# A change to a kernel

A Trainium2 kernel in raw Bass. Each change is traced through the code before it is run; then its result is given, and at the end why.

## The inputs

From the reference program:

~~~python
D_MODEL = 1024
BATCH = 1
SEQ = 1024
DEPTH = 1
DEC_BATCH = 1
DEC_SEQ = 32
PAST_LEN = 256
CHUNK = 64
N_HEADS_A = 16
N_KV_A = 2
HEAD_DIM_A = 64
GROUP_A = N_HEADS_A // N_KV_A
WINDOW = 128
WINDOW_CHUNKS = WINDOW // CHUNK
KV_WIN = min(WINDOW, PAST_LEN)
N_HEADS_B = 4
DQK_B = 128
DV_B = 256
D_FF = 2816
CONV_W = 3
LN_EPS = 1e-5
ALPHA = (2 * DEPTH) ** 0.25
BETA = (8 * DEPTH) ** -0.25
Q_A = N_HEADS_A * HEAD_DIM_A
KV_A_W = N_KV_A * HEAD_DIM_A
QK_B = N_HEADS_B * DQK_B
V_B = N_HEADS_B * DV_B
Z_PARTS = (Q_A, KV_A_W, KV_A_W, QK_B, QK_B, V_B, N_HEADS_B, N_HEADS_B, V_B, D_MODEL, D_MODEL)
Z_WIDTH = int(sum(Z_PARTS))
Z_OFFSETS = tuple(int(v) for v in np.cumsum(Z_PARTS)[:-1])
kernel_name = 'streaming_swa_mlstm_convffn_hybrid_step'
~~~

The reference program's inputs, by name, type and shape:

~~~text
x_prompt: float32 [1, 1024, 1024]
x_sample: float32 [1, 32, 1024]
cache_attn_k: float32 [1, 1, 128, 2, 64]
cache_attn_v: float32 [1, 1, 128, 2, 64]
state_mlstm_C: float32 [1, 1, 4, 256, 128]
state_mlstm_n: float32 [1, 1, 4, 128]
state_mlstm_m: float32 [1, 1, 4]
state_ffn_conv: float32 [1, 1, 2, 5632]
c_prompt: float32 [1, 1024]
c_sample: float32 [1, 1024]
w_ada: float32 [1, 1024, 6144]
b_ada: float32 [1, 6144]
w_in: float32 [1, 1024, 6408]
b_igate: float32 [1, 4]
b_fgate: float32 [1, 4]
attn_sinks: float32 [1, 16]
mlstm_norm_w: float32 [1, 1024]
w_proj_a: float32 [1, 1024, 1024]
w_proj_b: float32 [1, 1024, 1024]
w_out: float32 [1, 1024, 1024]
ln1_w: float32 [1, 1024]
ln1_b: float32 [1, 1024]
w_up: float32 [1, 1024, 5632]
b_up: float32 [1, 5632]
conv_w: float32 [1, 3, 5632]
conv_b: float32 [1, 5632]
w_down: float32 [1, 2816, 1024]
ln2_w: float32 [1, 1024]
ln2_b: float32 [1, 1024]
~~~

## The kernel

This version passes the check below. Parts that the changes do not touch are left out, as marked.

~~~python
from contextlib import ExitStack
import numpy as np
import concourse.bass as bass
from concourse import mybir
F32 = mybir.dt.float32
F32R = mybir.dt.float32r
ALU = mybir.AluOpType
ACT = mybir.ActivationFunctionType
AX = mybir.AxisListType
P = 128
D = 1024
KT = D // P
TP, TS = 1024, 32
T = TP + TS
NT = 3
NW = T // NT
CH = 64
NCH = TP // CH
BAND = 3 * CH
WIN = 128
HB, DV = 4, 256
LC = 128
NLC = TP // LC
UT = 5632 // P
FG = UT // 4
UW = T + 4
CW = UW - 2
ALPHA = 2.0 ** 0.25
EPS = 1e-5
KB_SCALE = 128.0 ** -0.5
P_ATT = 11
P_ML = P_ATT + NCH + 1
PPC = 3
P_PA = P_ML + 3 * KT
P_PB = P_PA + KT
P_OUT = P_PB + KT
P_FFN = P_OUT + KT
N_SPILL = P_PA - P_ATT
Q_O, Q_GB, Q_GA = 17, 25, 33
C_BADA, C_L1W, C_L1B, C_L2W, C_L2B, C_NW, C_C, C_SINK, C_BI, C_BF, C_M0, C_S4 = 0, 48, 56, 64, 72, 80, 88, 104, 112, 113, 114, 115
N_SMALL = 118
N_ADAT = 4 * 8
FF = 5632 // P // 4
NSLOT = 3
TAIL = 3
def ffn_panels():
    order = [("u", 0, i) for i in range(4)]
    for j in range(1, FF - TAIL + 1):
        order += [("u", j, 0), ("u", j, 1), ("d", j - 1, 0), ("u", j, 2), ("u", j, 3), ("d", j - 1, 1)]
    order += [("u", j, i) for j in range(FF - TAIL + 1, FF) for i in range(4)]
    return order + [("d", j, s) for j in range(FF - TAIL, FF) for s in range(2)]
PANEL = {key: P_FFN + q for q, key in enumerate(ffn_panels())}
N_PANEL = P_FFN + len(PANEL)
WO_PANELS = range(P_OUT + 2, P_OUT + KT)
TAIL_PANELS = range(N_PANEL - 2 * TAIL + NSLOT, N_PANEL)
RING = [p for p in range(N_PANEL) if p not in WO_PANELS and p not in TAIL_PANELS]
SLOT = {p: r % NSLOT for r, p in enumerate(RING)}
def bank_fills():
    order = [("o", 0, n) for n in range(NT)]
    for n in range(NT):
        for m in range(1, KT):
            order.append(("o", m, n))
            if m == 2 and n:
                order += [("s", 0, n - 1), ("q", 0, n - 1)]
    order += [("u", 0, 0, 0), ("s", 0, 2), ("q", 0, 2), ("u", 0, 0, 1)]
    order += [("u", 0, i, n) for i in (1, 2) for n in (0, 1)]
    order += [("u", 0, i, 2) for i in range(3)] + [("u", 0, 3, n) for n in range(NT)]
    for j in range(1, FF):
        for h in range(2):
            order += [("u", j, i, n) for i in (2 * h, 2 * h + 1) for n in range(NT)]
            if j <= FF - TAIL:
                order += [("d", j - 1, m, n) for m in range(4 * h, 4 * h + 4) for n in range(NT)]
    for n in range(NT):
        for m in range(KT):
            order.append(("t", m, n))
            if m == 2 and n:
                order += [("s", 1, n - 1), ("q", 1, n - 1)]
    order += [("s", 1, 2), ("q", 1, 2)]
    return order
FILLS = bank_fills()
BANK = {key: (g % 8, g // 8) for g, key in enumerate(FILLS)}
def rank(ln, m, n):
    if ln == 0:
        return n if m == 0 else NT + n * (KT - 1) + m - 1
    return KT * NT + n * KT + m
BRANCH_ORDER = tuple((s[0], int(s[1])) for s in "a0 a1 g2 y0 g3 a2 g4 y1 a3 g5 y2 y3 a4 g6 y4 y5 a5 g7 y6 y7 a6 a7".split())
def ml_part(c):
    if isinstance(c, int) and c >= NLC - 2:
        return PPC * (NLC - 2) + 2 * (c - NLC + 2), (0, 3, 6, 9, 12)
    return c * PPC, ((6, 9, 12, 15, 18) if isinstance(c, int) and c == 0 else (0, 5, 9, 14, 18))
def wait(eng, sem, v):
    if isinstance(v, int) and v <= 0:
        return
    eng.wait_ge(sem, v)
def build(nc, io):
    ctx = ExitStack()
    with ctx:
        W0 = 1152
        RAW_B, WHL_B = 2 * D * 4, NSLOT * 2 * D * 4
        A_B = 2 * KT * T * 4
        C_B = KT * T * 4
# ... lines 102 to 108 left out
        place = {"end": 0}
        def at(name, shape, off, dt=F32):
            n = int(np.prod(shape[1:])) * 4
            place["end"] = off + n
            return nc.alloc_sbuf_tensor_at(name, shape, dt, offset=off)
        def after(name, shape, dt=F32):
            return at(name, shape, (place["end"] + 31) // 32 * 32, dt)
        raw = at("w_raw", [P, 2, D], o_raw)
        whl = at("w_hilo", [P, NSLOT, 2, D], o_whl, F32R)
        XA = at("x_hilo_a", [P, 2, KT, T], o_A, F32R)
        XB = at("x_hilo_b", [P, 2, KT, T], o_B, F32R)
        XC = at("x_c", [P, KT, T], o_C)
        ST = at("stage", [P, 4, UW], o_S)
# ... lines 122 to 174 left out
        hh = after("h_tok", [P, HB, DV])
        hn = at("hn_tok", [P, HB, DV], place["end"])
        dn = after("den", [P, 2])
        bst = after("bn_st", [P, HB, 6])
        mv = after("mean_var", [P, HB, 2])
        rstd = after("rstd", [P, HB])
        hT = after("hn_feat", [P, KT, LC])
        assert place["end"] <= o_rows, (place["end"], o_rows)
        rowI = ST[0:HB, 2, 0:T]
        rowF = ST[0:HB, 3, 0:T]
        fa = at("ffn_act", [P, 2, 2, 2, T], o_B, F32R)
        ub = after("u_rows", [P, 4, UW])
        fc = after("ffn_consts", [P, FG, 4, 8])
        cs = after("conv_out", [P, FG, 4, 4])
        lsum = after("ln_sums", [P, 2, T])
        assert place["end"] <= o_C
        wo = at("w_out_hilo", [P, KT - 2, 2, D], o_B, F32R)
        assert place["end"] <= o_B + 16 * T + 16 * UW + 16 * T
        wt = at("w_tail_hilo", [P, len(TAIL_PANELS), 2, D], o_A, F32R)
        ft = after("ffn_act_tail", [P, 2, 2, T], F32R)
        acc = ctx.enter_context(nc.psum_tensor("acc", [P, NT, 512], F32))
        px = ctx.enter_context(nc.psum_tensor("px", [P, 5, 512], F32))
        def sem(name):
            return ctx.enter_context(nc.semaphore(name))
        raw_in = [sem("raw_in0"), sem("raw_in1")]
        raw_used, w_hi, w_ready = sem("raw_used"), sem("w_hi"), sem("w_ready")
        acc_ready = [sem(f"acc_ready{n}") for n in range(NT)]
        acc_free = [sem(f"acc_free{n}") for n in range(NT)]
        small_in, c_in, x_in = sem("small_in"), sem("c_in"), [sem(f"x_in{i}") for i in range(KT)]
# ... lines 204 to 230 left out
        u_rdy, cv_a, cv_d, gl_rdy, pr_rdy, fa_hi, fa_lo = (sem(n) for n in ("u_rdy", "cv_a", "cv_d", "gl_rdy", "pr_rdy", "fa_hi", "fa_lo"))
        y_rdy, y_out, cs_out = sem("y_rdy"), sem("y_out"), sem("cs_out")
        block = ctx.enter_context(nc.Block())
        def hslot(q):
            return ST[:, 1 + q % 6 // 3, (q % 3) * NW:(q % 3 + 1) * NW]
        def sqslot(q):
            return ST[:, 3, (q % 2) * NW:(q % 2 + 1) * NW]
        def bank(key):
            b = BANK[key][0]
            return acc[:, b, 0:NW] if b < NT else px[:, b - NT, 0:NW]
        def ready(key):
            b, r = BANK[key]
            return bk_ready[b], r + 1
        def weights(p):
            return wo[:, p - WO_PANELS[0], :, :] if p in WO_PANELS else wt[:, p - TAIL_PANELS[0], :, :] if p in TAIL_PANELS else whl[:, SLOT[p], :, :]
        adaT_tmp = at("adaT_tmp", [P, 2, D], o_S + 8192)[:, :, :]
        def yb_stage(m):
            return (ST[:, 0, 0:T], ST[:, 1, 0:T]) if m % 2 == 0 else (XC[:, KT - 2, :], XC[:, KT - 1, :])
        def pieces(n):
            a, b = n * NW, (n + 1) * NW
            return [(a, b, 0)] if b <= TP else [(a, TP, 0), (TP, b, 1)]
        @block.sync
        def _(sp):
            def panel(p):
                wait(sp, raw_used, p - 1)
                sp.dma_start(raw[:, p % 2, :], io["w_panels"][p]).then_inc(raw_in[p % 2], 16)
            def adaT_load(q):
                wait(sp, adaT_used, q - 3)
                sp.dma_start(adaT[:, q % 4, :], io["w_adaT"][q]).then_inc(adaT_in[q % 4], 16)
# ... lines 260 to 284 left out
        def _(pool):
            def split(p):
# ... lines 287 to 290 left out
                elif p in TAIL_PANELS:
                    pool.wait_ge(*ready(("u", FG - 1, 3, NT - 1)))
                elif p >= NSLOT:
                    used = RING[RING.index(p) - NSLOT]
# ... lines 295 to 301 left out
                to = weights(p)
                nc.gpsimd.tensor_copy(to[:, 0, :], raw[:, s, :]).then_inc(w_hi, 1)
                pool.wait_ge(w_hi, p + 1)
                nc.gpsimd.tensor_tensor(to[:, 1, :], raw[:, s, :], to[:, 0, :].bitcast(F32), ALU.subtract).then_inc(w_ready, 1)
                pool.wait_ge(w_ready, p + 1)
                pool.sem_inc(raw_used, 1)
            def h2_low(n, k):
                q = n * KT + k
                cols = slice(n * NW, (n + 1) * NW)
                pool.wait_ge(h2_hi, q + 1)
                nc.gpsimd.tensor_tensor(XA[:, 1, k, cols], hslot(q), XA[:, 0, k, cols].bitcast(F32), ALU.subtract).then_inc(h2_lo, 1)
            for p in range(P_FFN + 2):
                split(p)
# ... lines 315 to 322 left out
        def _(pe):
            mm = nc.tensor.matmul
            def gemm_half(p, slot, n, half, rhs):
                if n == 0 and half == 0:
                    pe.wait_ge(w_ready, p + 1)
                if half == 0:
                    wait(pe, acc_free[n], p)
                for k in range(half * KT // 2, (half + 1) * KT // 2):
                    for j, (wi, xi) in enumerate(((0, 0), (0, 1), (1, 0))):
                        last = mm(acc[:, n, 0:NW], whl[:, slot, wi, k * P:(k + 1) * P], rhs[:, xi, k, n * NW:(n + 1) * NW],
                                  start=(k == 0 and j == 0), stop=(k == KT - 1 and j == 2))
                if half == 1:
                    last.then_inc(acc_ready[n], 1)
            def gemm(p, slot, n, rhs):
                for half in range(2):
                    gemm_half(p, slot, n, half, rhs)
# ... lines 339 to 379 left out
            def att_scores(c, a, par, g, w, kb):
                if g == 0:
                    pe.wait_ge(st_rdy, c + 1)
                wait(pe, s_used, a)
                if g == 0:
                    if w > kb:
                        nc.tensor.transpose(px[0:w - kb, 0, 384:512], vs[:, par, 0:w - kb], ident[:, :])
                    nc.tensor.transpose(px[0:kb, 1, 384:512], vs[:, par, w - kb:w], ident[:, :])
                for j in range(4):
                    last = mm(px[:, j // 2, (j % 2) * BAND:(j % 2) * BAND + w], qs[:, par, 4 * g + j, :], ks[:, par, g, 0:w],
                              start=True, stop=True, skip_group_check=True)
                last.then_inc(s_rdy, 1)
            def att_transpose(a, g, w, kb):
                pe.wait_ge(pn_rdy, a + 1)
                wait(pe, pt_rdy, a)
                for j in range(4):
                    if w > kb:
                        nc.tensor.transpose(px[0:w - kb, 2, j * P:(j + 1) * P], pb[:, g, j, 0:w - kb], ident[:, :])
                    last = nc.tensor.transpose(px[0:kb, 3, j * P:(j + 1) * P], pb[:, g, j, w - kb:w], ident[:, :])
                last.then_inc(tr_rdy, 1)
            def att_values(a, par, g, w, kb):
                pe.wait_ge(pt_rdy, a + 1)
                wait(pe, o_used, a)
                outs = [px[64 * e:64 * e + 64, 4, 0:4 * CH] for e in range(2)]
                if w > kb:
                    for e in range(2):
                        mm(outs[e], vt[0:w - kb, par, 0, g * 64:g * 64 + 64], pta[0:w - kb, :, 64 * e:64 * e + 64],
                           start=True, stop=False, skip_group_check=True)
                for e in range(2):
                    last = mm(outs[e], vt[0:kb, par, 1, g * 64:g * 64 + 64], ptb[0:kb, :, 64 * e:64 * e + 64],
                              start=(w == kb), stop=True, skip_group_check=True)
                last.then_inc(pv_rdy, 1)
# ... lines 412 to 442 left out
            for c in range(NLC + 1):
                L = LC if c < NLC else TS
# ... lines 445 to 450 left out
            def ml_unit(c, r, par, h, L):
# ... lines 452 to 456 left out
                def share(n):
                    for i in part[:n]:
                        b = i // 6
                        slot = SLOT[P_ML + b + q0]
                        gemm_half(q0 + (P_ML + b), slot, *divmod(i % 6, 2), XA)
                    del part[:n]
# ... lines 463 to 468 left out
                tok = slice(c * LC, c * LC + L) if isinstance(c, int) else bass.ds(c * LC, L)
                mm(px[:, 0, P:P + L], sel[:, h, :], rowR[:, tok], start=True, stop=True).then_inc(sr_rdy, 1)
                wait(pe, kv_rdy, u)
                nc.tensor.transpose(px[0:L, 1, 0:P], z[:, h, 0:L], ident[:, :])
# ... lines 473 to 480 left out
                mm(px[0:L, 2, 0:DV + 1], qg[:, 0:L], st, start=False, stop=True)
                mm(px[:, 3, 0:DV + 1], kw[0:L, :], va[0:L, :], start=True, stop=True).then_inc(nu_rdy, 1)
                share(1)
                if not (isinstance(c, int) and c == 0) and h in (1, 2):
                    ml_turn(c - 1, h - 1, LC)
                share(2)
            def ml_turn(c, b, L):
                if b == 0:
                    pe.wait_ge(hn_rdy, c + 1)
                wait(pe, ht_cp, c * 2 + b)
                for j in range(4):
                    last = nc.tensor.transpose(px[:, 4, j * P:j * P + L], hn[0:L, 2 * b + j // 2, (j % 2) * P:(j % 2) * P + P],
                                               ident[0:L, 0:L])
                last.then_inc(ht_rdy, 1)
# ... lines 495 to 506 left out
            def panels8(p0, rhs, first=0):
                for i in range(first, KT // 2):
                    for s in range(2):
                        for n in range(NT):
                            gemm(i * 2 + p0 + s, SLOT[i * 2 + p0 + s], n, rhs)
            def gemm_first(p, rhs, ready):
                pe.wait_ge(w_ready, p + 1)
                for k in range(KT):
                    pe.wait_ge(ready, k + 1)
                    for j, (wi, xi) in enumerate(((0, 0), (0, 1), (1, 0))):
                        for n in range(NT):
                            if k == 0 and j == 0:
                                pe.wait_ge(acc_free[n], p)
                            last = mm(acc[:, n, 0:NW], whl[:, SLOT[p], wi, k * P:(k + 1) * P], rhs[:, xi, k, n * NW:(n + 1) * NW],
                                      start=(k == 0 and j == 0), stop=(k == KT - 1 and j == 2))
                            if k == KT - 1 and j == 2:
                                last.then_inc(acc_ready[n], 1)
# ... lines 524 to 535 left out
            filled = iter(FILLS)
            def fill(key):
                assert next(filled) == key, key
                b, r = BANK[key]
                if r:
                    pe.wait_ge(bk_free[b], r)
                elif b < NT:
                    pe.wait_ge(acc_free[b], P_OUT)
                return bank(key)
            def out_tile(m, n):
                to, w = fill(("o", m, n)), weights(P_OUT + m)
                if n == 0:
                    pe.wait_ge(w_ready, P_OUT + m + 1)
                for k in range(KT):
                    for j, (wi, xi) in enumerate(((0, 0), (0, 1), (1, 0))):
                        last = mm(to, w[:, wi, k * P:(k + 1) * P], XA[:, xi, k, n * NW:(n + 1) * NW],
                                  start=(k == 0 and j == 0), stop=(k == KT - 1 and j == 2))
                last.then_inc(ready(("o", m, n))[0], 1)
            def ln_means(ln, n):
                cols = slice(n * NW, (n + 1) * NW)
                count = (KT - 1) * (NT * ln + n + 1)
                to = fill(("s", ln, n))
                pe.wait_ge(s1_add, count)
                mm(to, ones[:, :], lsum[:, 0, cols], start=True, stop=True).then_inc(ready(("s", ln, n))[0], 1)
                to = fill(("q", ln, n))
                pe.wait_ge(sq_used, count)
                mm(to, ones[:, :], lsum[:, 1, cols], start=True, stop=True).then_inc(ready(("q", ln, n))[0], 1)
            def up(j, i, n):
                p = PANEL["u", j, i]
                to, w = fill(("u", j, i, n)), weights(p)
                if n == 0:
                    pe.wait_ge(w_ready, p + 1)
                for k in range(KT):
                    if j == 0 and i == 0:
                        pe.wait_ge(h2_lo, KT * n + k + 1)
                    for q, (wi, xi) in enumerate(((0, 0), (0, 1), (1, 0))):
                        last = mm(to, w[:, wi, k * P:(k + 1) * P], XA[:, xi, k, n * NW:(n + 1) * NW],
                                  start=(k == 0 and q == 0), stop=(k == KT - 1 and q == 2))
                last.then_inc(ready(("u", j, i, n))[0], 1)
            def down_part(to, j, m, n, first, last):
                w = weights(PANEL["d", j, m // 4])
                act = ft[:, :, :, :] if j == FG - 1 else fa[:, j % 2, :, :, :]
                for k in range(2):
                    col = ((m % 4) * 2 + k) * P
                    for q, (wi, xi) in enumerate(((0, 0), (0, 1), (1, 0))):
                        done = mm(to, w[:, wi, col:col + P], act[:, xi, k, n * NW:(n + 1) * NW],
                                  start=(first and k == 0 and q == 0), stop=(last and k == 1 and q == 2))
                return done
            def down(j, m, n):
                to = fill(("d", j, m, n))
                if n == 0 and m == 0:
                    pe.wait_ge(fa_lo, j * 2 + 2)
                if n == 0 and m % 4 == 0:
                    pe.wait_ge(w_ready, PANEL["d", j, m // 4] + 1)
                down_part(to, j, m, n, True, True).then_inc(ready(("d", j, m, n))[0], 1)
            def down_last(to, m, n, groups):
                for j in groups:
                    if n == 0 and m == 0:
                        pe.wait_ge(fa_lo, j * 2 + 2)
                    if n == 0 and m % 4 == 0:
                        pe.wait_ge(w_ready, PANEL["d", j, m // 4] + 1)
                    done = down_part(to, j, m, n, j == FG - TAIL, j == FG - 1)
                if groups[-1] == FG - 1:
                    done.then_inc(ready(("t", m, n))[0], 1)
            first = [fill(("o", 0, n)) for n in range(NT)]
            pe.wait_ge(w_ready, P_OUT + 1)
            w = weights(P_OUT)
            for k in range(KT):
                pe.wait_ge(mg_lo, k + 1)
                for j, (wi, xi) in enumerate(((0, 0), (0, 1), (1, 0))):
                    for n in range(NT):
                        last = mm(first[n], w[:, wi, k * P:(k + 1) * P], XA[:, xi, k, n * NW:(n + 1) * NW],
                                  start=(k == 0 and j == 0), stop=(k == KT - 1 and j == 2))
                        if k == KT - 1 and j == 2:
# ... lines 610 to 618 left out
            for i in (1, 2):
                for n in range(2):
                    up(0, i, n)
            for i in range(3):
                up(0, i, 2)
            for n in range(NT):
                up(0, 3, n)
            for j in range(1, FG):
                for h in range(2):
                    for i in (2 * h, 2 * h + 1):
                        for n in range(NT):
                            up(j, i, n)
                    if j <= FG - TAIL:
                        for m in range(4 * h, 4 * h + 4):
                            for n in range(NT):
                                down(j - 1, m, n)
            open_banks = [fill(("t", m, 0)) for m in range(KT)]
            for m in range(KT):
                down_last(open_banks[m], m, 0, range(FG - TAIL, FG - 1))
            for m in range(KT):
                down_last(open_banks[m], m, 0, range(FG - 1, FG))
            for n in range(1, NT):
                for m in range(KT):
                    down_last(fill(("t", m, n)), m, n, range(FG - TAIL, FG))
                    if m == 2:
                        ln_means(1, n - 1)
            ln_means(1, 2)
            assert next(filled, None) is None
        @block.scalar
        def _(act):
            A = nc.scalar.activation
# ... lines 650 to 654 left out
            for m in range(KT + 1):
# ... lines 656 to 659 left out
                if m >= 1:
                    act.wait_ge(h_tmp, m)
                    A(XA[:, 0, m - 1, :], ST[:, (m - 1) % 4, 0:T], ACT.Copy).then_inc(h_hi, 1)
            act.wait_ge(ada_col, KT)
            act.dma_start(alibi[:, :, :], io["alibi"]).then_inc(kv_in, 16)
            act.dma_start(kk[:, :, TP:TP + WIN], io["k_cache"]).then_inc(kv_in, 16)
            act.dma_start(vv[:, TP:TP + WIN], io["v_cache"]).then_inc(kv_in, 16)
            def take(M, n, dsts, src=acc):
                act.wait_ge(acc_ready[n], M + 1)
                for dst, a, b in dsts:
                    last = A(dst, src[:, n, a:b], ACT.Copy)
                last.then_inc(acc_free[n], 1)
                return last
            def q_evac(m):
                for n in range(NT):
                    dst = XC[:, m, n * NW:(n + 1) * NW] if isinstance(m, int) else \
                        XC[:, bass.ds(m, 1), n * NW:(n + 1) * NW].rearrange("p o w -> p (o w)")
                    take(m, n, [(dst, 0, NW)], px if isinstance(m, int) and m == 1 else acc)
# ... lines 678 to 708 left out
            def att_exp(a, g, w):
                act.wait_ge(mx_rdy, a + 1)
                for j in range(4):
                    A(pb[:, g, j, 0:w], pb[:, g, j, 0:w], ACT.Exp, bias=nmx[:, g, j:j + 1], accum_out=rsum[:, g, j:j + 1])
                A(esk[:, g, :], esk[:, g, :], ACT.Exp).then_inc(ex_rdy, 1)
            def att_ptake(a, w, kb):
                act.wait_ge(tr_rdy, a + 1)
                wait(act, pv_rdy, a)
                if w > kb:
                    A(pta[0:w - kb, :, :], px[0:w - kb, 2, :].rearrange("p (j q) -> p j q", j=4), ACT.Copy)
                A(ptb[0:kb, :, :], px[0:kb, 3, :].rearrange("p (j q) -> p j q", j=4), ACT.Copy).then_inc(pt_rdy, 1)
            def spill_take(M, n, slot):
                act.wait_ge(acc_ready[n], M + 1)
                A(ST[:, slot, n * NW:(n + 1) * NW], acc[:, n, 0:NW], ACT.Copy).then_inc(acc_free[n], 1)
            def spill_free(slot, rounds):
                wait(act, sp_out[slot], rounds * 16)
            def spill_store(q, slot):
                act.drain().then_inc(sp_cp, 1)
                act.wait_ge(sp_cp, q + 1)
                act.dma_start(io["zs"][bass.ds(q, 1), :, :].rearrange("o p n -> p (o n)"), ST[:, slot, 0:T]).then_inc(sp_out[slot], 16)
            def att_chunk(c, r, par, w, wp, kbp, wn):
                kb = TS if isinstance(c, int) and c == NCH else CH
# ... lines 731 to 778 left out
            def load_chunk(c, par, L):
                tok = slice(c * LC, c * LC + L) if isinstance(c, int) else bass.ds(c * LC, L)
                act.dma_start(zc[:, par, :, 0:L], io["zs"][1:17, :, tok].rearrange("q p t -> p q t")).then_inc(zc_in[par], 16)
# ... lines 782 to 798 left out
            for c in range(NLC + 1):
                L = LC if c < NLC else TS
# ... lines 801 to 803 left out
            def ya_round(n):
                act.wait_ge(acc_ready[n], P_PA)
                for k in range(KT):
                    A(XA[:, 0, k, n * NW:(n + 1) * NW], XC[:, k, n * NW:(n + 1) * NW], ACT.Copy).then_inc(ya_hi, 1)
# ... lines 808 to 836 left out
            def ml_turn(c, b, L):
                act.wait_ge(ht_rdy, c * 2 + b + 1)
                if b == 0:
                    wait(act, hs_out, c * 16)
                A(hT[:, 4 * b:4 * b + 4, 0:L], px[:, 4, :].rearrange("p (j q) -> p j q", j=4)[:, :, 0:L], ACT.Copy).then_inc(ht_cp, 1)
                if b == 1:
                    act.wait_ge(ht_cp, c * 2 + 2)
                    tok = slice(c * LC, c * LC + L) if isinstance(c, int) else bass.ds(c * LC, L)
                    act.dma_start(io["hs"][:, :, tok].rearrange("j p t -> p j t"), hT[:, :, 0:L]).then_inc(hs_out, 16)
# ... lines 846 to 858 left out
            def load_gate(q0, m, s, used):
                wait(act, gt_used, used)
                act.dma_start(ST[:, 2 + s, 0:T], io["zs"][q0 + m]).then_inc(gt_in[s], 16)
            ya_round(1)
            act.wait_ge(sp_out[0], 16 * (Q_GA // 2 + 1))
# ... lines 864 to 867 left out
            for m in range(2):
                act.wait_ge(gt_in[m], 16)
                A(ST[:, 2 + m, 0:T], ST[:, 2 + m, 0:T], ACT.Sigmoid).then_inc(gt_rdy, 1)
            for b in range(2):
                ml_turn(NLC, b, TS)
            act.wait_ge(e_done, 4 * NLC + 4)
            act.dma_start(io["c_out"].rearrange("s p h v -> p s h v"), cst[:, :, :, :]).then_inc(st_out, 16)
            act.dma_start(io["m_out"][0], rowM[:, TP - 1:TP]).then_inc(st_out, 16)
            act.dma_start(io["m_out"][1], rowM[:, T - 1:T]).then_inc(st_out, 16)
            act.wait_ge(sp_out[0], 16 * ((N_SPILL + 1) // 2))
# ... lines 878 to 880 left out
            def load_yb(m):
                wait(act, yb_lo, m - 1)
                act.dma_start(yb_stage(m)[0], io["zs"][Q_O + m]).then_inc(og_in[m % 2], 16)
                act.dma_start(yb_stage(m)[1], io["hs"][m]).then_inc(hn_in[m % 2], 16)
# ... lines 885 to 887 left out
            for kind, m in BRANCH_ORDER:
                if kind == "a":
                    if m >= 2:
                        act.wait_ge(gt_in[m % 2], 16 * (m // 2 + 1))
                        A(ST[:, 2 + m % 2, 0:T], ST[:, 2 + m % 2, 0:T], ACT.Sigmoid).then_inc(gt_rdy, 1)
                elif kind == "g":
                    load_gate(Q_GA, m, m % 2, m - 1)
# ... lines 895 to 903 left out
            for m in range(KT):
                act.wait_ge(gt_in[m % 2], 16 * (4 + m // 2 + 1))
                A(ST[:, 2 + m % 2, 0:T], ST[:, 2 + m % 2, 0:T], ACT.Sigmoid).then_inc(gt_rdy, 1)
                act.wait_ge(mg_rdy, m + 1)
                act.dma_start(XC[:, m, :], io["x"][:, m, :]).then_inc(x_in[m], 16)
                A(XA[:, 0, m, :], ST[:, 0, 0:T], ACT.Copy).then_inc(mg_hi, 1)
                if m + 2 < KT:
                    load_gate(Q_GB, m + 2, m % 2, KT + m + 1)
            act.dma_start(fc[:, :, :, :], io["ffn_consts"]).then_inc(fc_in, 16)
            def ln_square(ln, m, n):
                cols = slice(n * NW, (n + 1) * NW)
                act.wait_ge(r_rdy, rank(ln, m, n) + 1)
                q = (KT - 1) * (NT * ln + n) + m - 1
                if m:
                    wait(act, sq_used, q - 1)
                A(sqslot(q) if m else lsum[:, 1, cols], XC[:, m, cols], ACT.Square).then_inc(ln_sq, 1)
            def ln_mean(ln, n):
                act.wait_ge(*ready(("s", ln, n)))
                A(ln_c[:, n % 2, :], bank(("s", ln, n)), ACT.Copy)
                A(ln_r[:, n % 2, :], bank(("s", ln, n)), ACT.Square).then_inc(bk_free[BANK["s", ln, n][0]], 1)
                act.drain().then_inc(ln_mc, 1)
            def ln_sqrt(ln, n):
                act.wait_ge(ln_v, NT * ln + n + 1)
                A(ln_r[:, n % 2, :], ln_x[:, :], ACT.Sqrt).then_inc(ln_s, 1)
            def h2_high(n, k):
                q = n * KT + k
                act.wait_ge(ln_t, n * KT // 2 + k // 2 + 1)
                wait(act, h2_lo, q - 5)
                for a, b, s in pieces(n):
                    A(hslot(q)[:, a - n * NW:b - n * NW], XC[:, k, a:b], ACT.Identity, scale=der[:, s, k:k + 1],
                      bias=der[:, 2 + s, k:k + 1])
                for a, b, s in pieces(n):
                    last = A(XA[:, 0, k, a:b], XC[:, k, a:b], ACT.Identity, scale=der[:, s, k:k + 1], bias=der[:, 2 + s, k:k + 1])
                last.then_inc(h2_hi, 1)
            def up_take(j, i, n):
                if n == 0:
                    wait(act, cv_d, j * 4 + i - 3)
                    A(ub[:, i, TP + 2:TP + 4], fc[:, j, i, 5:7], ACT.Copy)
                act.wait_ge(*ready(("u", j, i, n)))
                src = bank(("u", j, i, n))
                for a, b, s in pieces(n):
                    last = A(ub[:, i, 2 + a + 2 * s:2 + b + 2 * s], src[:, a - n * NW:b - n * NW], ACT.Identity,
                             bias=fc[:, j, i, 0:1])
                last.then_inc(bk_free[BANK["u", j, i, n][0]], 1)
            def up_tap(j, i):
                act.drain().then_inc(u_rdy, 1)
                wait(act, fa_lo, j * 2)
                A(ST[:, i, 0:CW], ub[:, i, 2:UW], ACT.Identity, scale=fc[:, j, i, 3:4], bias=fc[:, j, i, 4:5]).then_inc(cv_a, 1)
            def ffn_gelu(j, i):
                act.wait_ge(cv_d, j * 4 + i + 1)
                A(ST[:, i, 0:CW], ST[:, i, 0:CW], ACT.Gelu_apprx_tanh).then_inc(gl_rdy, 1)
            def ffn_round(j, t):
                act.wait_ge(pr_rdy, j * 2 + t + 1)
                to = ft[:, 0, t, :] if j == FG - 1 else fa[:, j % 2, 0, t, :]
                A(to[:, 0:TP], ST[:, t, 0:TP], ACT.Copy)
                A(to[:, TP:T], ST[:, t, TP + 2:CW], ACT.Copy).then_inc(fa_hi, 1)
            for n in range(NT):
                ln_square(0, 0, n)
            for m in range(1, KT):
                ln_square(0, m, 0)
            for n in range(1, NT):
                ln_square(0, 1, n)
                ln_square(0, 2, n)
# ... lines 967 to 976 left out
            for q, (i, n) in enumerate(((0, 0), (0, 1), (1, 0), (1, 1))):
                up_take(0, i, n)
                h2_high(2, 2 * q)
                h2_high(2, 2 * q + 1)
            up_take(0, 2, 0)
            up_take(0, 2, 1)
            for i in range(3):
                up_take(0, i, 2)
                up_tap(0, i)
            for j in range(FG):
                for i in range(3 if j == 0 else 0, 4):
                    for n in range(NT):
                        up_take(j, i, n)
                    up_tap(j, i)
                ffn_gelu(j, 2)
                ffn_gelu(j, 3)
                ffn_round(j, 0)
                ffn_round(j, 1)
            act.wait_ge(cs_out, 1)
            act.dma_start(io["cs_out"], cs[:, :, :, :]).then_inc(cs_out, 16)
            def ln_scale(n, i):
                cols = slice(n * NW, (n + 1) * NW)
                act.wait_ge(ln_t, (NT + n) * KT // 2 + i + 1)
                for k in (2 * i, 2 * i + 1):
                    last = A(XC[:, k, cols], XC[:, k, cols], ACT.Identity, scale=small[:, C_L2W + k:C_L2W + k + 1],
                             bias=small[:, C_L2B + k:C_L2B + k + 1])
                last.then_inc(y_rdy, 1)
            for m in range(KT):
# ... lines 1005 to 1020 left out
        def _(dve):
            V = nc.vector
# ... lines 1023 to 1031 left out
            def h_low(k):
                dve.wait_ge(h_hi, k + 1)
                V.tensor_tensor(XA[:, 1, k, :], ST[:, k % 4, 0:T], XA[:, 0, k, :].bitcast(F32), ALU.subtract).then_inc(h_lo, 1)
            for m in range(KT):
                dve.wait_ge(ada_col, m + 1)
# ... lines 1037 to 1049 left out
            def ada_four(m):
                for i in range(4):
                    dve.wait_ge(adaT_in[i], (m + 1) * 16)
                    for s in range(2):
                        V.tensor_tensor_reduce(adaT_tmp[:, s, :], adaT[:, i, :], sbc[:, s, :], 1.0, 0.0, ALU.mult, ALU.add,
                                                      ast[:, i, s:s + 1])
                    dve.drain().then_inc(adaT_used, 1)
                at4 = slice(16 + 4 * m, 20 + 4 * m) if isinstance(m, int) else bass.ds(m * 4 + 16, 4)
                bt4 = slice(C_BADA + 16 + 4 * m, C_BADA + 20 + 4 * m) if isinstance(m, int) else bass.ds(m * 4 + (C_BADA + 16), 4)
                V.tensor_tensor(modf[:, at4, :], ast[:, :, :], small[:, bt4].unsqueeze(2).to_broadcast([P, 4, 2]), ALU.add)
                dve.drain()
# ... lines 1061 to 1095 left out
            def alo(c, w):
                return 0 if isinstance(c, int) and c == NCH else BAND - w
            def att_norm(a, g, w):
                dve.wait_ge(ex_rdy, a + 1)
                V.tensor_tensor(rden[:, :], rsum[:, g, :], esk[:, g, :], ALU.add)
                dve.drain()
                V.reciprocal(rden[:, :], rden[:, :])
                dve.drain()
                V.tensor_tensor(pb[:, g, :, 0:w], pb[:, g, :, 0:w], rden[:, :].unsqueeze(2).to_broadcast([P, 4, w]), ALU.mult)\
                 .then_inc(pn_rdy, 1)
            def att_take(c, a, g):
                dve.wait_ge(pv_rdy, a + 1)
                n = TS if isinstance(c, int) and c == NCH else CH
                tok = slice(c * CH, c * CH + n) if isinstance(c, int) else bass.ds(c * CH, n)
                V.tensor_copy(XC[:, 4 * g:4 * g + 4, tok], px[:, 4, 0:4 * CH].rearrange("p (j q) -> p j q", j=4)[:, :, 0:n])\
                 .then_inc(o_used, 1)
            def att_chunk(c, par, w, wp):
                kb = TS if isinstance(c, int) and c == NCH else CH
                att_max(c, c * 2, par, 0, w, kb)
                if wp:
                    att_take(c - 1, c * 2 - 1, 1)
                att_norm(c * 2, 0, w)
                att_max(c, c * 2 + 1, par, 1, w, kb)
                att_take(c, c * 2, 0)
                att_norm(c * 2 + 1, 1, w)
# ... lines 1121 to 1165 left out
            def ya_low(n):
                cols = slice(n * NW, (n + 1) * NW)
                for k in range(KT):
                    dve.wait_ge(ya_hi, n * KT + k + 1)
                    V.tensor_tensor(XA[:, 1, k, cols], XC[:, k, cols], XA[:, 0, k, cols].bitcast(F32), ALU.subtract)\
                     .then_inc(ya_lo, 1)
            def ml_unit(c, par, h, L):
                u = c * 4 + h
                ci = c if isinstance(c, int) else None
                def col(t, n=L):
                    return t[0:n, c, h:h + 1] if ci is not None else \
                        t[0:n, bass.ds(c, 1), h:h + 1].rearrange("p a b -> p (a b)")
                dve.wait_ge(sr_rdy, u + 1)
                V.tensor_copy(rs[:, 0:L], px[:, 0, P:P + L])
                dve.drain()
                V.scalar_tensor_tensor(wd[0:L, 0:L], rs[0:L, 0:L], col(at_c), cmask[0:L, 0:L], ALU.add, ALU.add).then_inc(d_rdy, 1)
                dve.wait_ge(wg_rdy, u + 1)
                V.scalar_tensor_tensor(pt[0:L, 0:L], px[0:L, 0, 0:L], KB_SCALE, wd[0:L, 0:L], ALU.mult, ALU.mult)
# ... lines 1184 to 1206 left out
            def ml_norm(c, L):
                dve.wait_ge(sd_rdy, c + 1)
                wait(dve, ht_rdy, c * 2)
                V.reciprocal(rstd[0:L, :], rstd[0:L, :])
                dve.drain()
                for h in range(HB):
                    last = V.tensor_scalar(hn[0:L, h, :], hh[0:L, h, :], mv[0:L, h, 0:1], rstd[0:L, h:h + 1],
                                           ALU.subtract, ALU.mult)
                dve.drain().then_inc(hn_rdy, 1)
# ... lines 1216 to 1228 left out
            for kind, m in BRANCH_ORDER:
# ... lines 1230 to 1238 left out
                elif kind == "y":
# ... lines 1240 to 1243 left out
                    dve.wait_ge(yb_hi, m + 1)
                    V.tensor_tensor(XB[:, 1, m, :], og, XB[:, 0, m, :].bitcast(F32), ALU.subtract).then_inc(yb_lo, 1)
            for m in range(KT):
                dve.wait_ge(gt_rdy, KT + m + 1)
# ... lines 1248 to 1251 left out
                dve.drain().then_inc(gt_used, 1)
                V.tensor_tensor(ST[:, 0, 0:T], ST[:, 0, 0:T], XC[:, m, :], ALU.add).then_inc(mg_rdy, 1)
                dve.wait_ge(mg_hi, m + 1)
                V.tensor_tensor(XA[:, 1, m, :], ST[:, 0, 0:T], XA[:, 0, m, :].bitcast(F32), ALU.subtract).then_inc(mg_lo, 1)
                dve.drain()
            def out_take(m, n):
                if n == 0 or m:
                    dve.wait_ge(x_in[m], 32)
                dve.wait_ge(*ready(("o", m, n)))
                src = bank(("o", m, n))
                for a, b, s in pieces(n):
                    last = V.scalar_tensor_tensor(XC[:, m, a:b], src[:, a - n * NW:b - n * NW], mod[:, 2, m, s:s + 1], XC[:, m, a:b],
                                                  ALU.mult, ALU.add)
                last.then_inc(bk_free[BANK["o", m, n][0]], 1)
                dve.drain().then_inc(r_rdy, 1)
            def ln_add_square(ln, m, n):
                cols = slice(n * NW, (n + 1) * NW)
                dve.wait_ge(ln_sq, rank(ln, m, n) + 1)
                q = (KT - 1) * (NT * ln + n) + m - 1
                V.tensor_tensor(lsum[:, 1, cols], lsum[:, 1, cols], sqslot(q), ALU.add).then_inc(sq_used, 1)
            def ln_var(ln, n):
                dve.wait_ge(ln_mc, NT * ln + n + 1)
                dve.wait_ge(*ready(("q", ln, n)))
                V.tensor_tensor(ln_x[:, :], bank(("q", ln, n)), ln_r[:, n % 2, :], ALU.subtract).then_inc(bk_free[BANK["q", ln, n][0]], 1)
                dve.drain()
                V.tensor_scalar(ln_x[:, :], ln_x[:, :], 0.0, EPS if ln else EPS / ALPHA ** 2, ALU.max, ALU.add)
                dve.drain()
                V.reciprocal(ln_x[:, :], ln_x[:, :]).then_inc(ln_v, 1)
            def ln_shift(ln, n):
                dve.wait_ge(ln_s, NT * ln + n + 1)
                V.scalar_tensor_tensor(ln_c[:, n % 2, :], ln_c[:, n % 2, :], -1.0, ln_r[:, n % 2, :], ALU.mult, ALU.mult)
                dve.drain()
            def ln_pair(n, k):
                pair = XC[:, k:k + 2, n * NW:(n + 1) * NW]
                V.tensor_tensor(pair, pair, ln_r[:, n % 2:n % 2 + 1, :].to_broadcast([P, 2, NW]), ALU.mult)
                dve.drain()
                V.tensor_tensor(pair, pair, ln_c[:, n % 2:n % 2 + 1, :].to_broadcast([P, 2, NW]), ALU.add).then_inc(ln_t, 1)
            def ln_add(ln, m, n):
                cols = slice(n * NW, (n + 1) * NW)
                V.tensor_tensor(lsum[:, 0, cols], XC[:, 0, cols] if m == 1 else lsum[:, 0, cols], XC[:, m, cols], ALU.add).then_inc(s1_add, 1)
# ... lines 1292 to 1309 left out
            ln_var(0, 2)
            ln_shift(0, 2)
            for k in range(0, KT, 2):
                ln_pair(2, k)
            dve.wait_ge(h2_hi, NT * KT)
            dve.drain()
            for k in range(KT):
                V.tensor_scalar(XC[:, k, :], XC[:, k, :], der[:, 4, k:k + 1], der[:, 5, k:k + 1], ALU.mult, ALU.add)
            def conv_first(j, i):
                dve.wait_ge(u_rdy, j * 4 + i + 1)
                V.tensor_copy(cs[:, j, i, 0:2], ub[:, i, TP:TP + 2])
                V.tensor_copy(cs[:, j, i, 2:4], ub[:, i, UW - 2:UW])
                dve.wait_ge(cv_a, j * 4 + i + 1)
                V.scalar_tensor_tensor(ST[:, i, 0:CW], ub[:, i, 0:CW], fc[:, j, i, 1:2], ST[:, i, 0:CW], ALU.mult, ALU.add)
            def conv_second(j, i):
                V.scalar_tensor_tensor(ST[:, i, 0:CW], ub[:, i, 1:CW + 1], fc[:, j, i, 2:3], ST[:, i, 0:CW], ALU.mult, ALU.add)\
                 .then_inc(cv_d, 1)
            def ffn_conv(j, i):
                conv_first(j, i)
                dve.drain()
                conv_second(j, i)
            def ffn_prod(j, t):
                dve.wait_ge(gl_rdy, j * 2 + t + 1)
                V.tensor_tensor(ST[:, t, 0:CW], ST[:, t, 0:CW], ST[:, 2 + t, 0:CW], ALU.mult).then_inc(pr_rdy, 1)
            def ffn_low(j, t):
                dve.wait_ge(fa_hi, j * 2 + t + 1)
                to = ft[:, :, t, :] if j == FG - 1 else fa[:, j % 2, :, t, :]
                V.tensor_tensor(to[:, 1, 0:TP], ST[:, t, 0:TP], to[:, 0, 0:TP].bitcast(F32), ALU.subtract)
                V.tensor_tensor(to[:, 1, TP:T], ST[:, t, TP + 2:CW], to[:, 0, TP:T].bitcast(F32), ALU.subtract).then_inc(fa_lo, 1)
            def down_take(key):
                m, n = key[-2:]
                dve.wait_ge(*ready(key))
                src = bank(key)
                for a, b, s in pieces(n):
                    last = V.scalar_tensor_tensor(XC[:, m, a:b], src[:, a - n * NW:b - n * NW], mod[:, 5, m, s:s + 1], XC[:, m, a:b],
                                                  ALU.mult, ALU.add)
                last.then_inc(bk_free[BANK[key][0]], 1)
                if key[0] == "t":
                    dve.drain().then_inc(r_rdy, 1)
            def down_row(j, m):
                for n in range(NT):
                    down_take(("d", j, m, n))
            dve.wait_ge(u_rdy, 1)
            V.memset(ub[:, :, 0:2], 0.0)
            dve.drain()
            for i in range(4):
                ffn_conv(0, i)
            for t in range(2):
                ffn_prod(0, t)
            for t in range(2):
                ffn_low(0, t)
            for j in range(1, FG - TAIL + 1):
                ffn_conv(j, 0)
                down_row(j - 1, 0)
                conv_first(j, 1)
# ... lines 1365 to 1368 left out
                down_row(j - 1, 3)
                ffn_conv(j, 2)
                down_row(j - 1, 4)
                conv_first(j, 3)
                down_row(j - 1, 5)
                dve.drain()
                conv_second(j, 3)
                down_row(j - 1, 6)
                ffn_prod(j, 0)
                down_row(j - 1, 7)
                ffn_prod(j, 1)
                ffn_low(j, 0)
                ffn_low(j, 1)
            for j in range(FG - TAIL + 1, FG):
                for i in range(4):
                    ffn_conv(j, i)
                for t in range(2):
                    ffn_prod(j, t)
                for t in range(2):
                    ffn_low(j, t)
            dve.drain().then_inc(cs_out, 1)
            for n in range(NT):
                for m in range(KT):
                    down_take(("t", m, n))
                    if m:
                        ln_add(1, m, n)
                    if m > 1:
                        ln_add_square(1, m - 1, n)
                    elif n and m == 0:
                        ln_add_square(1, KT - 1, n - 1)
# ... lines 1399 to 1410 left out
IN_SHAPES = {
# ... lines 1412 to 1416 left out
OUT_SHAPES = {
# ... lines 1418 to 1420 left out
def tiles(w):
    n = w.shape[1] // P
    return w.reshape(KT, P, n, P).transpose(2, 1, 0, 3).reshape(n, P, D)
def kernel(**inputs):
# ... lines 1425 to 1435 left out
    def up4(j):
        return [up[2 * j], up[2 * j + 1], up[UT // 2 + 2 * j], up[UT // 2 + 2 * j + 1]]
# ... lines 1438 to 1443 left out
    def cols(v):
        return v.reshape(-1, P).T
# ... lines 1446 to 1488 left out
    for name, shape in IN_SHAPES.items():
        feed[f"in_{name}"] = np.ascontiguousarray(arrays[name].reshape(shape), dtype=f)
        io[name] = nc.dram_tensor(f"in_{name}", shape, F32, kind="ExternalInput").ap()
    for name, shape in OUT_SHAPES.items():
        io[name] = nc.dram_tensor(f"out_{name}", shape, F32, kind="ExternalOutput").ap()
    io["zs"] = nc.dram_tensor("z_spill", (N_SPILL, P, T), F32, kind="Internal").ap()
    io["hs"] = nc.dram_tensor("h_spill", (KT, P, T), F32, kind="Internal").ap()
# ... lines 1496 to 1510 left out
~~~

## The check

Each version is built for the chip and then run in the instruction-level simulator with its race detector on. The run must end, and the outputs must be finite and agree with the reference within bounds. A version can fail by a data race, a semaphore race, a deadlock, NaN or inf, wrong values, a read of memory that it has not written, or a refusal by the build. The simulator fills memory that was never written with NaN and refuses most reads of bytes that still belong to an earlier tile.

## Change 1, to the kernel above

~~~diff
--- before.py
+++ after.py
@@ -43,11 +43,13 @@
 FF = 5632 // P // 4
 NSLOT = 3
 TAIL = 3
+def up_order(j):
+    return (0, 2, 1, 3) if j == FF - 1 else (0, 1, 2, 3)
 def ffn_panels():
     order = [("u", 0, i) for i in range(4)]
     for j in range(1, FF - TAIL + 1):
         order += [("u", j, 0), ("u", j, 1), ("d", j - 1, 0), ("u", j, 2), ("u", j, 3), ("d", j - 1, 1)]
-    order += [("u", j, i) for j in range(FF - TAIL + 1, FF) for i in range(4)]
+    order += [("u", j, i) for j in range(FF - TAIL + 1, FF) for i in up_order(j)]
     return order + [("d", j, s) for j in range(FF - TAIL, FF) for s in range(2)]
 PANEL = {key: P_FFN + q for q, key in enumerate(ffn_panels())}
 N_PANEL = P_FFN + len(PANEL)
@@ -67,7 +69,7 @@
     order += [("u", 0, i, 2) for i in range(3)] + [("u", 0, 3, n) for n in range(NT)]
     for j in range(1, FF):
         for h in range(2):
-            order += [("u", j, i, n) for i in (2 * h, 2 * h + 1) for n in range(NT)]
+            order += [("u", j, i, n) for i in up_order(j)[2 * h:2 * h + 2] for n in range(NT)]
             if j <= FF - TAIL:
                 order += [("d", j - 1, m, n) for m in range(4 * h, 4 * h + 4) for n in range(NT)]
     for n in range(NT):
@@ -625,18 +627,20 @@
                 up(0, 3, n)
             for j in range(1, FG):
                 for h in range(2):
-                    for i in (2 * h, 2 * h + 1):
+                    for i in up_order(j)[2 * h:2 * h + 2]:
                         for n in range(NT):
                             up(j, i, n)
                     if j <= FG - TAIL:
                         for m in range(4 * h, 4 * h + 4):
                             for n in range(NT):
                                 down(j - 1, m, n)
-            open_banks = [fill(("t", m, 0)) for m in range(KT)]
-            for m in range(KT):
+            open_banks = [fill(("t", m, 0)) for m in range(6)]
+            for m in range(6):
                 down_last(open_banks[m], m, 0, range(FG - TAIL, FG - 1))
-            for m in range(KT):
+            for m in range(6):
                 down_last(open_banks[m], m, 0, range(FG - 1, FG))
+            for m in range(6, KT):
+                down_last(fill(("t", m, 0)), m, 0, range(FG - TAIL, FG))
             for n in range(1, NT):
                 for m in range(KT):
                     down_last(fill(("t", m, n)), m, n, range(FG - TAIL, FG))
@@ -950,7 +954,7 @@
                 wait(act, fa_lo, j * 2)
                 A(ST[:, i, 0:CW], ub[:, i, 2:UW], ACT.Identity, scale=fc[:, j, i, 3:4], bias=fc[:, j, i, 4:5]).then_inc(cv_a, 1)
             def ffn_gelu(j, i):
-                act.wait_ge(cv_d, j * 4 + i + 1)
+                act.wait_ge(cv_d, j * 4 + up_order(j).index(i) + 1)
                 A(ST[:, i, 0:CW], ST[:, i, 0:CW], ACT.Gelu_apprx_tanh).then_inc(gl_rdy, 1)
             def ffn_round(j, t):
                 act.wait_ge(pr_rdy, j * 2 + t + 1)
@@ -983,7 +987,7 @@
             for i in range(3):
                 up_take(0, i, 2)
                 up_tap(0, i)
-            for j in range(FG):
+            for j in range(FG - 1):
                 for i in range(3 if j == 0 else 0, 4):
                     for n in range(NT):
                         up_take(j, i, n)
@@ -992,6 +996,16 @@
                 ffn_gelu(j, 3)
                 ffn_round(j, 0)
                 ffn_round(j, 1)
+            j = FG - 1
+            for i in up_order(j):
+                for n in range(NT):
+                    up_take(j, i, n)
+                up_tap(j, i)
+                if i >= 2:
+                    ffn_gelu(j, i)
+                if i == 1:
+                    ffn_round(j, 0)
+            ffn_round(j, 1)
             act.wait_ge(cs_out, 1)
             act.dma_start(io["cs_out"], cs[:, :, :, :]).then_inc(cs_out, 16)
             def ln_scale(n, i):
@@ -1316,10 +1330,11 @@
             for k in range(KT):
                 V.tensor_scalar(XC[:, k, :], XC[:, k, :], der[:, 4, k:k + 1], der[:, 5, k:k + 1], ALU.mult, ALU.add)
             def conv_first(j, i):
-                dve.wait_ge(u_rdy, j * 4 + i + 1)
+                at_i = j * 4 + up_order(j).index(i) + 1
+                dve.wait_ge(u_rdy, at_i)
                 V.tensor_copy(cs[:, j, i, 0:2], ub[:, i, TP:TP + 2])
                 V.tensor_copy(cs[:, j, i, 2:4], ub[:, i, UW - 2:UW])
-                dve.wait_ge(cv_a, j * 4 + i + 1)
+                dve.wait_ge(cv_a, at_i)
                 V.scalar_tensor_tensor(ST[:, i, 0:CW], ub[:, i, 0:CW], fc[:, j, i, 1:2], ST[:, i, 0:CW], ALU.mult, ALU.add)
             def conv_second(j, i):
                 V.scalar_tensor_tensor(ST[:, i, 0:CW], ub[:, i, 1:CW + 1], fc[:, j, i, 2:3], ST[:, i, 0:CW], ALU.mult, ALU.add)\
@@ -1379,13 +1394,21 @@
                 ffn_prod(j, 1)
                 ffn_low(j, 0)
                 ffn_low(j, 1)
-            for j in range(FG - TAIL + 1, FG):
+            for j in range(FG - TAIL + 1, FG - 1):
                 for i in range(4):
                     ffn_conv(j, i)
                 for t in range(2):
                     ffn_prod(j, t)
                 for t in range(2):
                     ffn_low(j, t)
+            ffn_conv(FG - 1, 0)
+            ffn_conv(FG - 1, 2)
+            ffn_prod(FG - 1, 0)
+            ffn_conv(FG - 1, 1)
+            ffn_low(FG - 1, 0)
+            ffn_conv(FG - 1, 3)
+            ffn_prod(FG - 1, 1)
+            ffn_low(FG - 1, 1)
             dve.drain().then_inc(cs_out, 1)
             for n in range(NT):
                 for m in range(KT):
~~~

### Trace

**Step 1. The diff, hunk by hunk.**
- Adds `up_order(j)`: (0, 2, 1, 3) for j = FF - 1 and (0, 1, 2, 3) otherwise. `ffn_panels()` uses it, so `PANEL` numbers change for the last group.
- `bank_fills()`: same reorder, touching `BANK` for `("u", 10, i, n)`.
- PE: `up` loop reordered. The open banks for "t", n = 0 go from 8 to 6, and m = 6, 7 are done afterwards in one pass.
- ACT `ffn_gelu`: the `cv_d` threshold follows the position in the order.
- ACT main loop: the last group is peeled, with gelu and `ffn_round(10, 0)` moved ahead of `up_take(10, 3, n)`. Touches `ub`, `ST`, `ft`, `gl_rdy`, `fa_hi`.
- DVE `conv_first`: `u_rdy` and `cv_a` thresholds follow the position.
- DVE: last group peeled, with `ffn_prod(10, 0)` and `ffn_low(10, 0)` moved ahead of conv 3. Touches `ST`, `ft`, `fa_lo`, `pr_rdy`.

**Step 2. Panel numbers and weights.** UT = 44, so FG = FF = 11 and the changed group is j = 10. Its panels now come as u0, u2, u1, u3, then d(8,0), d(8,1), d(9,0), d(9,1), d(10,0), d(10,1). PE runs `up` in the same order, each with `pe.wait_ge(w_ready, p + 1)` at n == 0, so the thresholds stay increasing. `TAIL_PANELS` is `range(N_PANEL - 6 + 3, N_PANEL)`: d(9,1), d(10,0), d(10,1). The host packing of `w_panels` and part of `split` are left out, so whether they follow `ffn_panels()` cannot be settled here.

**Step 3. Bank order on PE.** Do the fills agree with `FILLS`? Group 10 gives (0,n), (2,n), (1,n), (3,n) in both places, since `up_order(j)[2*h:2*h+2]` is (0, 2) and then (1, 3). The "t" fills for n = 0 are m = 0..5 and then 6, 7, as `FILLS` lists them. The assert in `fill` holds. If the first t fill is number g, the six open fills reuse the banks of g-8..g-3, the last being that of u(10,3,0). Tiles m = 6 and 7 reuse u(10,3,1) and u(10,3,2), and each waits on `bk_free[b]`. ACT frees these in `up_take` without waiting for a "t" fill, so there is no cycle.

**Step 4. Waits in the split `down_last`.** First pass, m = 0: `fa_lo` 18 and 20, and `w_ready` for d(8,0) and d(9,0). At m = 4: d(8,1) and d(9,1). Second pass: m = 0 waits `fa_lo` 22 and d(10,0), and m = 4 waits d(10,1). Tiles 6 and 7 come after all of these on the same queue. `first` is j == 8 and `last` is j == 10. Each accumulating tile has its own bank, so no group's start clears another's written bits. This closes.

**Step 5. Semaphore counts between ACT and DVE.** ACT for j = 10:
- i = 0: `u_rdy` 41, `cv_a` 41.
- i = 2: `u_rdy` 42, `cv_a` 42, then gelu waits `cv_d >= 40 + 1 + 1 = 42`.
- i = 1: position 2, count 43, then `ffn_round(10, 0)` waits `pr_rdy` 21.
- i = 3: count 44, gelu waits `cv_d` 44, then `ffn_round(10, 1)` waits `pr_rdy` 22.

DVE runs conv 0 (41), conv 2 (42), prod 0 (`gl_rdy` 21), conv 1 (43), low 0 (`fa_hi` 21), conv 3 (44), prod 1 (`gl_rdy` 22), low 1 (`fa_hi` 22). Walking both queues, each wait is met by something issued earlier on the other: gelu 2 before prod 0, tap 1 before conv 1, round 0 after prod 0. No deadlock.

**Step 6. Reuse of `ub` and `ST`.** `up_take` waits `cv_d` for `j * 4 + i - 3`: 37, 39, 38, 40 in the new order. Group 9 ran in natural order, where conv i of group 9 is count 37 + i, so each threshold still names the right row. The taps wait `fa_lo >= 20`, the end of `ffn_low(9, 1)`, so `ST` rows are free. `ST[:, 0]` is read by round 0 and low 0 while only rows 1 and 3 are being refilled. This closes.

**Step 7. The destination of the moved `ffn_round(10, 0)`.** It writes `ft[:, 0, 0, :]`. Where is `ft`? `wt = at("w_tail_hilo", [P, len(TAIL_PANELS), 2, D], o_A, F32R)` and then `ft = after(...)`. `wt` takes 3 × 2 × 1024 × 4 = 24576 bytes, already a multiple of 32, so `ft` starts at o_A + 24576. `XA` also starts at o_A and is 2 × 8 × 1056 × 4 = 67584 bytes, with rows of 4224 bytes.
- `ft[:, 0, 0, :]` covers 24576..28800. `XA[:, 0, 5, :]` covers 21120..25344 and `XA[:, 0, 6, :]` covers 25344..29568. The write therefore lands on row 5, columns 864..1055, and row 6, columns 0..863.
- `ft[:, 1, 0, :]`, written by `ffn_low(10, 0)`, covers 33024..37248: the end of `XA[:, 0, 7, :]` and most of `XA[:, 1, 0, :]`.

**Step 8. Who still reads `XA`?** `up(10, 3, n)` reads `XA[:, xi, k, n * NW:(n + 1) * NW]` for every k. Is it ordered before the write? Before round 0, ACT has waited only for `ready(("u", 10, 1, 2))` in `up_take(10, 1, 2)` and for `pr_rdy` 21. The latter comes from DVE, which at that point has depended only on units 0 and 2. Nothing there follows a PE read for unit 3. In the old code all four `up_take` calls came before the first `ffn_round`, so the wait for `("u", 10, 3, 2)` covered the last `XA` read. The tail weights keep that guard through `pool.wait_ge(*ready(("u", FG - 1, 3, NT - 1)))`, but `ft` has none left for t = 0.

**Step 9. Could PE be ordered the other way, or finished by chance?** The fills of u(10,3,n) reuse the banks of the fills eight earlier: (10,0,1), (10,0,2), (10,2,0). Those waits do not reach round 0. The Trainium skill's architecture page says the engines have separate instruction streams and are ordered only through semaphores. So `mm` reading `XA[:, 0, 6, 0:352]` and ACT writing those bytes are unordered in both directions. `ffn_low(10, 0)` adds a second such pair on DVE. `ffn_round(10, 1)` comes after `up_take(10, 3, 2)` and is safe.

**Step 10. Weighing.** Counts, bank order and the queue walk close. The unordered overwrite of `XA` by `ft` at t = 0 follows from printed addresses and waits on every schedule. Wrong values would be only its consequence if the write lands early. The forecast is a data race reported between ACT's `ffn_round(10, 0)` and PE's `up(10, 3, n)`.

Verdict before the run: it fails with a data race (chance of passing: 4 in 100).

### Result

The version failed with a data race.

~~~text
RaceCondition: Single-core race (core 0)
WRITE(ffn_act_tail_119) without proper synchronization with prior op READ(x_hilo_a_51) which is PE instruction #10838, but this WRITE is only synchronized with PE instructions through #10817.
Prior Instruction I-13582 :  PE Matmult out=[dt.float32@px_set+2048:[[2560, 128], [1, 352]]] in=[dt.float32r@x_hilo_a_51_set+6336:[[16896, 128], [1, 352]], dt.float32r@w_hilo_50_set+1792:[[6144, 128], [1, 128]]] start_tensor_calc=False stop_tensor_calc=False tile_size=(128, 128) tile_position=(0, 0) 
Current Instruction I-16546 : ACT Activation wait:S[pr_rdy]>=21 out=[dt.float32r@ffn_act_tail_119_set:[[4224, 128], [1, 1024]]] in=[dt.float32@stage_54_set:[[4240, 128], [1, 1024]], 0, 1, 0] func=ActivationFunctionType.Copy 
~~~

## Trying a fix

Steps 7 to 9 found this. The read at offset 6336 is `XA[:, 0, 6, 0:352]` in `up(10, 3, 0)`, PE #10838; the write is `ffn_round(10, 0)`, which follows PE only through #10817. A wait for unit 3's last matmul before that round also covers `ffn_low(10, 0)`.

~~~diff
--- before.py
+++ after.py
@@ -1005,4 +1005,5 @@
                     ffn_gelu(j, i)
                 if i == 1:
+                    act.wait_ge(*ready(("u", j, 3, NT - 1)))
                     ffn_round(j, 0)
             ffn_round(j, 1)
~~~

The wait puts every `XA` read before both `ft` writes at t = 0, on DVE through `fa_hi` 21. No cycle arises: unit 3 fills banks of (10,0,1), (10,0,2) and (10,2,0), freed earlier in ACT's queue. No count or address changes, and round 0 still precedes `up_take(10, 3, n)`. The remaining risk is a fault hidden behind this one, in left-out `split` or packing lines; passing is likely. Chance of passing: 90 in 100.

The patched version passed the check.

The run confirms that the added wait removes the reported race and that no further fault stops the check; the patched version was not run on a chip. It cures the fault: `up(10, 3, 2)`, the last of unit 3, reads columns of rows 5 and 6 that the first copy overwrites. It gives up the overlap of `ffn_round(10, 0)` and `ffn_low(10, 0)` with unit 3's matmuls, and holds back `up_take(10, 3, 0)`. No other printed place needs mending.

## Why change 1 failed

The rule comes from the message: a write over bytes that another engine still reads needs a wait that follows that read. In the passing kernel all four `up_take` calls came first, so the wait for `("u", 10, 3, 2)` covered these reads without being written for `ft`. On a chip, where the architecture page says engines are ordered only by semaphores, the matmuls could multiply overwritten activations (not run).

The trace in hindsight. The forecast before the first run was right: steps 7 to 9 decided it, and their recounted addresses hold. Step 8 has a false statement: it says "ACT has waited only for `ready(("u", 10, 1, 2))`" and `pr_rdy` 21. ACT had also waited for `cv_d` 42 in gelu 2, `cv_d` 38 and `fa_lo` 20, among others; none follows a unit 3 read, so the finding stands. The DVE pair of step 9 follows from the printed addresses and waits, though the message does not name it; the patched version orders it too. Step 2 left the host packing and `split` open; the pass of the patched version, which keeps the new panel order, settles them for the check.

To carry over. When a reorder moves a write ahead of a wait, and the written buffer is placed by offset over another tensor, work out the overlap and check that some remaining wait, direct or through another engine, covers the last use of the overlapped bytes of the old tensor by every other engine.
